# A change to a kernel

A Trainium2 kernel in raw Bass. Each change is traced through the code before it is run; then its result is given, and at the end why.

## The inputs

From the reference program:

~~~python
D_MODEL = 1024
BATCH = 1
SEQ = 256
DEPTH = 2
PLE_DIM = 256
N_EVEN = (DEPTH + 1) // 2
N_ODD = DEPTH // 2
DA_HEADS = 4
DA_HEAD_DIM = 64
DA_V_DIM = 2 * DA_HEAD_DIM
DA_QK_WIDTH = DA_HEADS * 2 * DA_HEAD_DIM
DA_WIDTH = DA_HEADS * DA_V_DIM
ROPE_THETA = 500000.0
ROT_DIM = DA_HEAD_DIM // 4
Q_BLOCK = 128
SC_WIDTH = 512
SC_WIDTH_CONV = 3
EVEN_IN_WIDTH = 3 * DA_QK_WIDTH // 2 * 2 // 2 * 0 + DA_QK_WIDTH * 2 + DA_WIDTH + 3 * SC_WIDTH
GM_WIDTH = D_MODEL
GM_GROUPS = 8
GM_GROUP_CH = GM_WIDTH // GM_GROUPS
GM_CHUNK = 128
D_FF = 2816
N_EXPERTS = 8
TOP_K = 2
MOE_BLOCK = 256
RMS_EPS = 1e-6
LN_EPS = 1e-5
HEAD_DIM = 64
D_MIX = D_MODEL
N_MIXERS = 4
N_GROUP_HEADS = D_MIX // (N_MIXERS * HEAD_DIM)
QB = 128
NEG = -1e30
TINY = 1e-30
BIG = 1e9
SWA_HEADS = N_GROUP_HEADS
SWA_KV_HEADS = 2
SWA_WINDOW = 128
MLA_HEADS = N_GROUP_HEADS
MLA_Q_RANK = 3 * D_MODEL // 16
MLA_KV_RANK = D_MODEL // 8
MLA_NOPE = 64
MLA_ROPE = 32
MLA_V = 64
ROPE_THETA_2 = 10000.0
NSA_CMP_LEN = 32
def setup_inputs(seed=0):
    out = dict(first_inputs(seed))
    for name, value in second_inputs(seed + 1).items():
        if name != "x":
            out[name + "_2"] = value
    return out
def setup_inputs(seed=0):
    import zlib
    import numpy as np
    out = dict(_drawn_inputs(seed))
    spreads = {}
    factors = {'ln_ple': 3.44,
     'c_ln_b': 4.944,
     'norm_mix_g_2': 8.0,
     'norm_mlp_g_2': 4.542,
     'b_ada_2': 2.674,
     'swa_sinks_2': 28.112,
     'mla_q_norm_g_2': 8.0,
     'mla_kv_norm_g_2': 8.0,
     'nsa_cmp_pos_k_2': 8.0,
     'nsa_cmp_pos_v_2': 31.15,
     'nsa_cmp_k_w1_2': 4.334,
     'nsa_cmp_k_w2_2': 4.198,
     'final_norm_g_2': 8.293}
    for name, (base, spread) in spreads.items():
        noise = np.random.default_rng([zlib.crc32(name.encode()), seed]).standard_normal(out[name].shape)
        drawn = base * np.exp(spread * noise) if base else spread * noise
        out[name] = jnp.asarray(drawn.astype(out[name].dtype))
    for name, factor in factors.items():
        out[name] = (out[name] * factor).astype(out[name].dtype)
    return out
~~~

## The kernel

This version passes the check below. Parts that the changes do not touch are left out, as marked.

~~~python
import math
from contextlib import ExitStack
import numpy as np
import concourse.bass as bass
from concourse import mybir
F32 = mybir.dt.float32
F32R = mybir.dt.float32r
I32 = mybir.dt.int32
U32 = mybir.dt.uint32
ALU = mybir.AluOpType
ACT = mybir.ActivationFunctionType
AX = mybir.AxisListType
P = 128
D = 1024
S = 256
KT = D // P
QB = S // P
BANK = 512
# ... lines 19 to 21 left out
PAIRS = 3
# ... lines 23 to 28 left out
NCMP = S // 16 - 1
RMS_EPS = 1e-6
# ... lines 31 to 45 left out
W_QK = 0
W_V = W_QK + 4
W_BCH = W_V + 2
W_OUT0 = W_BCH + 6
# ... lines 50 to 62 left out
def stream_order():
# ... lines 64 to 66 left out
    for n in range(SLOTS):
        if n in hosts:
            host, first, put = hosts[n], n, 0
        if host is not None:
# ... lines 71 to 88 left out
def buffers_of_halves():
    moe = range(2 * W_MOE, 2 * W_PLE1)
    buffer = [(m - moe.start) % MOE_PAIRS if m in moe else m % PAIRS for m in range(2 * SLOTS)]
    held, before = {}, []
# ... lines 93 to 97 left out
def reach(done):
    m = done
    while m < 2 * SLOTS and BEFORE[m] < done:
        m += 1
    return m
# ... lines 103 to 115 left out
COLS = {}
_at = 0
for _n, _w in [("gain", 80), ("subln", 1), ("conv", 12), ("invf", 1), ("bs", 8), ("router", 64),
# ... lines 119 to 123 left out
NCOLS = _at
FIRST_COLS = COLS["cmpw2"][0]
NORM_AT = {k: i for i, k in enumerate((0, 1, 2, 3, 5, 6, 7, 8, 9))}
GAINED_AT = {4: 0, 6: 4, 7: 8, 8: 12, 9: 16}
OWN_TILES, ACT_TILES = (0, 1, 4, 5), (2, 3, 6, 7)
SQUARES = (2, 3, 3, 3, 3, 2, 4, 3, 3, 3, 3)
# ... lines 130 to 136 stand in the diff
def mix_bank(block_layer, g):
    return 6 + g % 2 if block_layer is None else 6
def head_of(kind, u):
    return 2 * (u % 2) + u // 2 if kind in ("moba", "nsac", "nsas", "nsaw") else u
GROUP_BASE = [0, 4, 16]
# ... lines 142 to 145 left out
def build(nc, a, out):
    stream, consts, pos, lam_in, ln_rows, w_s, sinks, bada_rows, fin_row, x_in = (
        a[n] for n in ("stream", "consts", "pos", "lam", "ln_rows", "w_s", "sinks", "bada_rows", "fin_row", "x"))
    with ExitStack() as ctx:
# ... lines 150 to 153 left out
        ps = ctx.enter_context(nc.psum_tensor("ps", [P, 8, BANK], F32))
        ring = sb("ring", [P, RING, SLOT])
        w_hi = sb("w_hi", [P, PAIRS, HALF], F32R)
        w_lo = sb("w_lo", [P, PAIRS, HALF], F32R)
        x_hi = sb("x_hi", [P, KT, S], F32R)
        x_lo = sb("x_lo", [P, KT, S], F32R)
        h_hi = sb("h_hi", [P, 2, BANK], F32R)
        h_lo = sb("h_lo", [P, 2, BANK], F32R)
        resid = sb("resid", [P, QB, D])
        xT = sb("xT", [P, KT, S])
# ... lines 164 to 169 left out
        stat = sb("stat", [P, 16])
        neghalf = sb("neghalf", [P, 8])
        soft = sb("soft", [P, 4, 4, 4])
        csilu = sb("csilu", [P, KT])
# ... lines 174 to 178 left out
        sub8 = sb("sub8", [P, 1])
# ... lines 180 to 195 left out
        def col(name, a=0, n=None):
            lo, hi = COLS[name]
            return con[:, lo + a:(lo + a + n if n is not None else hi)]
        ident = col("ident")
        zqk = arena[:, 0:2048].rearrange("p (t s) -> p t s", s=S)
        zbch = arena[:, 2048:5120].rearrange("p (t s) -> p t s", s=S)
        v1 = arena[:, 5120:6144].rearrange("p (b n) -> p b n", b=QB)
        cos0, sin0 = arena[:, 6144:6400], arena[:, 6400:6656]
# ... lines 204 to 259 left out
        root_asked = sem("root_asked")
        root_ready = sem("root_ready")
# ... lines 262 to 277 left out
        roped = sem("roped")
# ... lines 279 to 289 left out
        catT_ready = sem("catT_ready")
        catT_hi = sem("catT_hi")
        catT_kept = sem("catT_kept")
# ... lines 293 to 369 left out
        def rep(ap, n):
            return ap.unsqueeze(1).broadcast_to([ap.shape[0], n, ap.shape[1]])
# ... lines 372 to 396 left out
        def _(pe):
# ... lines 398 to 405 left out
            def keep_warm(n, b):
                for _ in range(n):
                    pe.matmul(ps[:, b, :], x_hi[:, 6, 0:P], x_lo[:, 4:6, :].rearrange("p a s -> p (a s)"),
                              start=True, stop=True)
            def rowsT(k):
                def turn(t, f):
                    at = ps[:, 4 + f // 2, (f % 2) * S + t * P:(f % 2) * S + (t + 1) * P]
                    c = slice(f * P, (f + 1) * P)
                    return pe.transpose(at, (resid if k == 6 else rows)[:, t, c], ident)
# ... lines 415 to 419 left out
                for f in range(4):
                    turn(0, f)
                scaled(2)
                for f in range(KT):
                    if f == 4:
                        for late in range(4, KT):
                            turn(0, late)
                        scaled(3)
                    last = turn(1, f)
                    if f % 2:
                        last.then_inc(rowsT_ready, 1)
                if k != 4:
                    unsplit[0] = KT * NORM_AT[k]
            def x_tile(k):
                if unsplit[0] is not None:
                    pe.wait_ge(normed, unsplit[0] + k + 1)
                    if k == KT - 1:
                        unsplit[0] = None
            def feature_tile(m, b, i):
                w = half_slot(m, KT)
                for k in range(KT):
                    x_tile(k)
                    last = product(ps[:, b, i * S:(i + 1) * S], [v[:, k, :] for v in w],
                                   (x_hi[:, k, :], x_lo[:, k, :]), k == 0, k == KT - 1)
# ... lines 444 to 451 left out
            def row_tile(m, lhs, b0, start, stop):
                w = half_slot(m, 1)
                for t in range(QB):
                    row_part(w, t, lhs, b0, start, stop)
                    if t == 1:
                        row_end[0].then_inc(half_done, 1)
            def row_part(w, t, lhs, b0, start, stop):
                for h in range(2):
                    row_end[0] = product(ps[:, b0 + 2 * t + h, :], [v[:, t * P:(t + 1) * P] for v in lhs],
                                            [v[:, 0, h * BANK:(h + 1) * BANK] for v in w], start, stop)
            def last_rows(m, lhs, b0, start):
                w = []
                for t in range(QB):
                    for n in range(len(lhs)):
                        if t == 0:
                            w.append(half_slot(m + n, 1))
                        row_part(w[n], t, lhs[n], b0, start and n == 0, n == len(lhs) - 1)
                        if t == 1:
# ... lines 470 to 482 stand in the diff
                for k in range(KT):
                    if k == 4 and between is not None:
                        between()
                    if k % 2 == 0:
                        w = half_slot(2 * n0 + k // 2, 2)
                    for t in range(QB):
                        last = product(ps[:, b0 + t, :], [v[:, k, t * P:(t + 1) * P] for v in (x_hi, x_lo)],
                                       [v[:, k % 2, :] for v in w], k == 0, k == KT - 1)
                    if k % 2:
                        last.then_inc(half_done, 1)
            def cat_transpose(tiles_):
                for t in range(QB):
                    for half in range(tiles_ // 4):
# ... lines 496 to 499 left out
                        last.then_inc(catT_ready, 1)
            def attention_parts(layer):
                groups = attention_groups(layer)
                base = GROUP_BASE[0 if layer is None else layer + 1]
                def scores(i):
                    kind, qb, hg = groups[i]
                    g = base + i
                    b = score_bank(layer, g, i)
                    if i >= 1 and (layer is None or i <= TAIL):
                        pe.wait_ge(max_ready, g)
                    elif i >= 2:
                        pe.wait_ge(max_ready, g - 1)
                    kw = NCMP if kind == "nsac" else P * (qb + 1)
                    qs = slice(qb * P, (qb + 1) * P)
                    for u in range(4):
                        if kind == "diff":
                            r, h = 64 * (u // 2), 2 * hg + u % 2
                            q, k = zqk[r:r + 64, h, qs], zqk[r:r + 64, 4 + h, 0:kw]
                        elif kind == "swa":
                            r = 64 * (u // 2)
                            q, k = zT[r:r + 64, T_SWAQ + u % 2, qs], zT[r:r + 64, T_SWAK, 0:kw]
                        elif kind == "moba":
                            r = 64 * (u // 2)
                            q, k = zT[r:r + 64, T_MOBQ + u % 2, qs], zT[r:r + 64, T_MOBK + u % 2, 0:kw]
                        elif kind == "mla":
# ... lines 525 to 533 left out
                def transposes(i):
                    kind, qb, hg = groups[i]
# ... lines 536 to 538 left out
                    nkb = 1 if kind == "nsac" else qb + 1
# ... lines 540 to 546 left out
                def mix(i):
                    kind, qb, hg = groups[i]
# ... lines 549 to 598 left out
            def down(n, j, ready, first, final):
                pe.wait_ge(hid_ready, ready(j))
                lhs = [[v[:, j % 2, kk * S:(kk + 1) * S] for v in (h_hi, h_lo)] for kk in range(2)]
                if final:
                    last_rows(2 * n, lhs, 4, False)
                    return
                for kk in range(2):
                    row_tile(2 * n + kk, lhs[kk], 4, first and kk == 0, False)
# ... lines 607 to 617 left out
            def ada_columns(l, p0):
                for part in (p0, p0 + 1):
                    for f in range(KT):
                        c = KT * part + f
# ... lines 622 to 632 left out
            def rotations():
                pe.wait_ge(projT_kept, 4)
                pe.wait_ge(tables_in, 16)
                for t in range(8):
                    last = pe.matmul(ps[:, 4 + t // 2, (t % 2) * S:(t % 2 + 1) * S], col("rot0"), zqk[:, t, :],
# ... lines 638 to 640 left out
            value_rows(W_V, 0, rotations)
            def gate_tile(s, i):
                if i == 0 and s >= 2:
                    pe.wait_ge(projT_kept, 4 + s - 1)
                feature_tile(2 * (W_BCH + s) + i, 2 + s % 2, i)
            scores, transposes, mix = attention_parts(None)
            pe.wait_ge(roped, 1)
            pe.wait_ge(vrows_kept, 1)
# ... lines 649 to 664 stand in the diff
            swiglu(W_FFN0)
            def ple(layer, n0):
                row_product(n0, 0)
                pe.wait_ge(ple_split, layer + 1)
                last_rows(2 * (n0 + 4), [[v[:, 0, k * S:(k + 1) * S] for v in (h_hi, h_lo)] for k in range(2)], 4, True)
# ... lines 670 to 692 left out
            pe.wait_ge(catT_kept, 6)
# ... lines 694 to 696 left out
            for t in range(QB):
                for k in range(KT):
                    last = pe.matmul(ps[:, 0, t * 8:(t + 1) * 8], xT[:, k, t * P:(t + 1) * P],
                                     col("router", k * 8, 8), start=k == 0, stop=k == KT - 1)
# ... lines 701 to 717 left out
            def moe_up(m, k0, s, c0):
                w = half_slot(m, 2)
                for i in range(2):
                    k = k0 + i
                    last = product(ps[:, s % 2, :], [v[:, k, c0:c0 + P] for v in (x_hi, x_lo)],
                                   [v[:, i, :] for v in w], k == 0, k == KT - 1)
# ... lines 724 to 785 left out
            def expert(w, turn_, x):
# ... lines 787 to 800 left out
                def turn(j):
                    pe.wait_ge(w.hid_ready, e(J1, j + 1))
                    for i in range(2):
                        c = 256 * (j % 2) + i * P
                        last = pe.transpose(ps[:, 2, c:c + P], hid_rows[:, j % 2, i * P:(i + 1) * P], ident)
                    last.then_inc(w.hidT_ready, 1)
# ... lines 807 to 852 left out
            for l in range(2):
# ... lines 854 to 975 left out
                pe.wait_ge(catT_kept, 10 + 4 * l)
# ... lines 977 to 990 left out
        def _(dve):
            steps = [0]
            def link(ins):
                steps[0] += 1
                ins.then_inc(dve_step, 1)
                dve.wait_ge(dve_step, steps[0])
# ... lines 997 to 1015 left out
            def split_to(m_end):
                for m in range(split_at[0], min(m_end, split_end[0])):
                    if m % 2 == 0:
                        for slot in ada_before(m // 2):
                            fold(slot)
                    dve.wait_ge(hi_ready, m + 1)
                    a = m % 2 * HALF
                    hi, lo = half_buffer(m)
                    q = PLACE["work", m // 2]
                    dve.tensor_tensor(lo, ring[:, q % RING, a:a + HALF], hi.bitcast(F32), ALU.subtract)\
                        .then_inc(lo_ready, 1)
                    split_at[0] = m + 1
# ... lines 1028 to 1033 left out
            roots = [0]
            def root(src, n, scale, eps):
                dve.tensor_scalar(stat[:, 0:n], src, scale, eps, ALU.mult, ALU.add).then_inc(root_asked, 1)
                roots[0] += 1
                dve.wait_ge(root_ready, roots[0])
# ... lines 1039 to 1041 left out
            def ask_root(k, t):
# ... lines 1043 to 1048 left out
                elif t == 0:
                    if SQUARES[k] == 2:
                        link(dve.tensor_tensor_reduce(out=rows[:, 0, :], in0=resid[:, 0, :], in1=resid[:, 0, :],
                                                      scale=1.0, scalar=0.0, op0=ALU.mult, op1=ALU.add,
# ... lines 1053 to 1062 left out
                ins.then_inc(root_asked, 1)
# ... lines 1064 to 1066 left out
            def scale(k, t):
                dve.wait_ge(root_ready, asked[t])
# ... lines 1069 to 1084 left out
            def norm(k, gain, shift=None, next_half=None, before=None, between=None):
# ... lines 1086 to 1106 left out
                for f in range(KT):
                    for ahead_ in turns.get(f, ()):
                        modulate(ahead_)
                    dve.wait_ge(normed_hi, KT * NORM_AT[k] + (f + 1 if shift is not None else f // 2 * 2 + 2))
                    hi = x_hi[:, f, :].bitcast(F32)
# ... lines 1112 to 1121 left out
            def gain(k):
# ... lines 1123 to 1149 left out
            def attention_parts(layer):
                groups = attention_groups(layer)
                base = GROUP_BASE[0 if layer is None else layer + 1]
                def soften(i):
                    kind, qb, hg = groups[i]
# ... lines 1155 to 1159 left out
                    scale = 96.0 ** -0.5 if kind == "mla" else 0.125
# ... lines 1161 to 1165 left out
                    else:
                        table = {"swa": col("window", qb * S, kw), "nsac": col("nsac", qb * NCMP, NCMP)}
# ... lines 1168 to 1178 left out
                    if kind == "nsac":
                        dve.tensor_scalar(m, m, GUARD, -scale, ALU.max, ALU.mult).then_inc(max_ready, 1)
                    else:
                        dve.tensor_scalar(m, m, -scale, None, ALU.mult).then_inc(max_ready, 1)
                def finish(i):
                    kind, qb, hg = groups[i]
# ... lines 1185 to 1189 left out
                    w = P if kind == "diff" else 64
                    src = ps[:, mix_bank(layer, g), 0:4 * w].rearrange("p (u n) -> p u n", u=4)
                    if kind == "diff":
# ... lines 1193 to 1196 left out
                        link(dve.tensor_tensor(rows[:, qb, hg * S:(hg + 1) * S], xT[:, 0, :], xT[:, 1, :], ALU.add))
                        return
                    m0 = {"swa": 0, "mla": 256, "moba": 768}.get(kind, 512)
                    dst = rows[:, qb, m0:m0 + 256].rearrange("p (u n) -> p u n", u=4)
                    if kind.startswith("nsa"):
                        b = "csw".index(kind[3])
                        if (kind, qb) == ("nsas", 0):
                            dve.wait_ge(gates_ready, layer + 1)
                        link(dve.tensor_tensor(coef, rden, gates[:, qb, 4 * b:4 * b + 4], ALU.mult))
# ... lines 1206 to 1232 left out
            def hidden(j, ready, done, paired):
                split_to(2 * done + PAIRS)
# ... lines 1235 to 1237 left out
                if paired:
                    slots_done(done)
                    other = ps[:, 2 * p + 1, :]
                if hids[0]:
                    dve.wait_ge(hid_ready, hids[0])
# ... lines 1243 to 1248 stand in the diff
                    t, h = (n, 0) if count == 2 else (n // 2, n % 2)
                    at = slice(None), slice(4 * h, 4 * h + 4), slice(t * P, (t + 1) * P)
                    src = ps[:, 4 + 2 * t + h, :].rearrange("p (f s) -> p f s", f=4)
                    hi = x_hi[at].bitcast(F32)
                    if gain is None:
                        ins = dve.tensor_tensor(x_lo[at], src, hi, ALU.subtract)
                    else:
                        ins = dve.scalar_tensor_tensor(out=x_lo[at], in0=src, scalar=gain, in1=hi,
                                                       op0=ALU.mult, op1=ALU.subtract)
                    ins.then_inc(catT_kept, 1)
# ... lines 1259 to 1263 left out
            def scale_columns(l, i):
                dve.wait_ge(ada_taken, 2 * l + i + 1)
                dve.scalar_tensor_tensor(out=modg[:, i, :], in0=ada[:, 16 * i + 8:16 * i + 16], scalar=1.0,
                                         in1=gain(6 + 2 * l + i), op0=ALU.add, op1=ALU.mult).then_inc(modg_ready, 1)
# ... lines 1268 to 1272 left out
            scale(0, 0)
            norm(0, gain(0), next_half=1)
            split_to(PAIRS + 1)
# ... lines 1276 to 1281 left out
            split_to(PAIRS + 2)
# ... lines 1283 to 1292 left out
            split_to(PAIRS + 4)
            for i in range(2):
                link(dve.tensor_tensor_reduce(out=rows[:, 0, 0:64], in0=lamv[:, 128 * i:128 * i + 64],
                                              in1=lamv[:, 128 * i + 64:128 * i + 128], scale=1.0, scalar=0.0,
                                              op0=ALU.mult, op1=ALU.add, accum_out=lam[:, i:i + 1]))
            dve.memset(lam[:, 4:8], 1.0).then_inc(lam_asked, 1)
            split_to(2 * W_V + PAIRS)
            dve.wait_ge(lam_exp, 1)
            link(dve.tensor_tensor(lam[:, 0:1], lam[:, 3:4], lam[:, 2:3], ALU.subtract))
            link(dve.tensor_scalar(lam[:, 0:1], lam[:, 0:1], -LAMBDA_INIT, None, ALU.add))
            for i in (6, 7):
                dve.tensor_copy(lam[:, i:i + 1], lam[:, 0:1])
            link(dve.tensor_scalar(sub8[:, :], col("subln"), 1.0 - LAMBDA_INIT, None, ALU.mult))
            dve.wait_ge(tables_in, 16)
            dve.wait_ge(rot_ready, 1)
# ... lines 1308 to 1329 stand in the diff
                                                       scalar=col("conv", 3 * i + tap, 1), in1=zh[:, i, lag:S],
                                                       op0=ALU.mult, op1=ALU.add)
                    link(ins)
            soften, finish = attention_parts(None)
            soften(0)
            for i in range(4):
                split_to(reach(2 * (W_BCH + i)))
                if i >= 1:
# ... lines 1338 to 1366 stand in the diff
            norm(1, gain(1), next_half=2 * (W_OUT0 + 4) + 2)
            for j in range(J1):
                hidden(j, lambda j: j + 1, W_FFN0 + swiglu_up(j) + 1, True)
            def split_ple(layer):
                split(h_hi[:, 0, :], h_lo[:, 0, :], col("ple", 2 * S * layer, 2 * S)).then_inc(ple_split, 1)
            add_branch(2, W_FFN0 + 3 * J1)
            norm(2, gain(2), next_half=2 * W_PLE0 + 1)
            split_ple(0)
            def ple(layer, k, last=None):
# ... lines 1376 to 1378 left out
                for t in range(QB):
# ... lines 1380 to 1383 left out
                    for half in range(2):
# ... lines 1385 to 1389 left out
                        if last is not None and half == 1:
# ... lines 1391 to 1394 left out
                scale(k, 0)
# ... lines 1396 to 1399 left out
            norm(3, gain(3), next_half=2 * W_CIN + 1, between=both_columns)
# ... lines 1401 to 1403 left out
            for t in range(QB):
# ... lines 1405 to 1409 left out
                link(dve.tensor_copy(stat[:, 8 + t:9 + t], mv[:, t, 1:2]))
            root(stat[:, 8:10], 2, 1.0, LN_EPS)
            dve.wait_ge(ln_in, 16 * 3)
            for t in range(QB):
                link(dve.tensor_scalar(v_rows[:, t, :], v_rows[:, t, :], mv[:, t, 0:1], stat[:, t:t + 1],
                                       ALU.subtract, ALU.mult))
# ... lines 1416 to 1427 left out
            keep_cat(4, 2)
            add_branch(4, W_COUT + 4, first_half=1)
            norm(4, gain(4))
# ... lines 1431 to 1477 left out
            def take(w, counts, c0=0):
                for h in range(2):
                    dve.wait_ge(w.gathered_hi, counts[h])
                    f = slice(4 * h, 4 * h + 4)
                    dve.tensor_tensor(x_lo[:, f, c0:c0 + P], ps[:, 6 + h, :].rearrange("p (f c) -> p f c", f=4), x_hi[:, f, c0:c0 + P].bitcast(F32),
                                      ALU.subtract).then_inc(w.gathered_lo, 1)
            def moe_lo(s):
                dve.wait_ge(moe.hidT_hi, s + 1)
                c = 256 * (s % 2)
                dve.tensor_tensor(h_lo[:, s % 2, 0:256], ps[:, 2, c:c + 256], h_hi[:, s % 2, 0:256].bitcast(F32),
                                  ALU.subtract).then_inc(moe.hidT_lo, 1)
# ... lines 1489 to 1525 left out
            def expert(w, turn, x, at):
                def e(per, plus):
                    return turn * (2 * per) + (x * per + plus)
                def ahead(halves):
                    for m in range(at[0], min(x * EH + halves + PAIRS, BODY)):
                        dve.wait_ge(w.hi_ready, turn * BODY + (2 * w.first + m + 1))
                        a = m % 2 * HALF
                        dve.tensor_tensor(w_lo[:, m % PAIRS, :], ring[:, m // 2 % RING, a:a + HALF],
                                          w_hi[:, m % PAIRS, :].bitcast(F32), ALU.subtract).then_inc(w.lo_ready, 1)
                        at[0] = m + 1
                def lo(j):
                    dve.wait_ge(w.hidT_hi, e(J1, j + 1))
                    c = 256 * (j % 2)
                    dve.tensor_tensor(h_lo[:, j % 2, 0:256], ps[:, 2, c:c + 256], h_hi[:, j % 2, 0:256].bitcast(F32),
                                      ALU.subtract).then_inc(w.hidT_lo, 1)
# ... lines 1541 to 1681 left out
        def _(act):
            steps = [0]
            def link(ins):
                steps[0] += 1
                ins.then_inc(act_step, 1)
                act.wait_ge(act_step, steps[0])
            split_at, split_end = [0], [2 * W_PLE1]
            def split_to(m_end):
                for m in range(split_at[0], min(m_end, split_end[0])):
                    q, a = PLACE["work", m // 2], m % 2 * HALF
                    act.wait_ge(landed[q % RING], 16 * (q // RING + 1))
                    if BEFORE[m] >= 0:
                        act.wait_ge(half_done, BEFORE[m] + 1)
                    act.activation(half_buffer(m)[0], ring[:, q % RING, a:a + HALF], ACT.Copy).then_inc(hi_ready, 1)
                    split_at[0] = m + 1
# ... lines 1697 to 1699 left out
            def square(src, junk, n):
                act.activation(junk, src, ACT.Square, accum_out=stat[:, n:n + 1]).then_inc(squared, 1)
# ... lines 1702 to 1723 left out
            def norm_hi(k, splits=None, between=None):
# ... lines 1725 to 1737 left out
                for f in range(KT):
                    if k < 6:
                        ins = act.activation(x_hi[:, f, :], tile_(f), ACT.Copy, scale=col("gain", 8 * k + f, 1))
                    else:
# ... lines 1742 to 1747 left out
                        ins = act.activation(x_hi[:, f, :], xT[:, f, :], ACT.Copy)
# ... lines 1749 to 1757 left out
            def keep_tiles(dst, count, n0, first=0):
                for s in range(first, count):
                    slots_done(n0 + s + 1)
                    act.activation(dst[:, 2 * s:2 * s + 2, :].rearrange("p a s -> p (a s)"),
                                   ps[:, s % 4, :], ACT.Copy).then_inc(projT_kept, 1)
            def keep_input(n0, s):
# ... lines 1764 to 1766 left out
                if t != T_KC:
                    ins = act.activation(zT[:, t:t + 2, :], src, ACT.Copy)
                else:
                    for half, to in ((0, 0), (0, 1), (1, 0), (1, 1)):
                        t = (T_KC, T_VC)[half]
                        ins = act.activation(zT[64 * to:64 * to + 64, t:t + 2, :],
                                             src[64 * half:64 * half + 64], ACT.Copy)
                ins.then_inc(projT_kept, 1)
            def attention_parts(layer):
                groups = attention_groups(layer)
                base = GROUP_BASE[0 if layer is None else layer + 1]
                def exps(i):
                    kind, qb, hg = groups[i]
                    g = base + i
                    kw = NCMP if kind == "nsac" else P * (qb + 1) + (kind == "swa")
                    act.wait_ge(max_ready, g + 1)
                    for u in range(4):
                        o = head_of(kind, u)
                        sc = score[:, g % 2, u, 0:kw]
                        ins = act.activation(sc, sc, ACT.Exp, bias=soft[:, g % 4, 0, u:u + 1],
                                             scale=96.0 ** -0.5 if kind == "mla" else 0.125,
                                             accum_out=soft[:, g % 4, 1, o:o + 1])
                    ins.then_inc(exp_ready, 1)
                def keep(i):
                    kind, qb, hg = groups[i]
                    g = base + i
                    nkb = 1 if kind == "nsac" else qb + 1
# ... lines 1794 to 1797 left out
                    act.activation(probT[0:kp, g % 2, 0:4 * nkb, :].rearrange("p a b -> p (a b)"),
                                   bank(4, 2)[0:kp, 0:4 * nkb * P], ACT.Copy).then_inc(probT_kept, 1)
                return exps, keep
            def attention_rest(parts, first, count):
                exps, keep = parts
                for i in range(first, count):
# ... lines 1804 to 1809 stand in the diff
                    t, half = (n, 0) if count == 2 else (n // 2, n % 2)
                    act.activation(x_hi[:, 4 * half:4 * half + 4, t * P:(t + 1) * P],
                                   ps[:, 4 + 2 * t + half, :].rearrange("p (f s) -> p f s", f=4),
                                   ACT.Copy, scale=1.0 if gain is None else gain).then_inc(catT_hi, 1)
            def activations(j, done, func, paired):
                slots_done(done)
# ... lines 1816 to 1819 left out
            keep_tiles(zqk, 4, W_QK)
            act.wait_ge(angles_ready, 1)
            act.activation(sin0, ang, ACT.Sin).then_inc(sines_ready, 1)
            act.activation(cos0, turns, ACT.Sin).then_inc(sines_ready, 1)
            act.wait_ge(lam_asked, 1)
            act.activation(lam[:, 2:4], lam[:, 0:2], ACT.Exp).then_inc(lam_exp, 1)
            slots_done(W_V + 2)
            act.activation(v1.rearrange("p b n -> p (b n)"), bank(0, 2), ACT.Copy).then_inc(vrows_kept, 1)
            def keep_gate_tile(s):
                slots_done(W_BCH + s + 1)
                t = BCH_TILE[s]
                act.activation(zbch[:, t:t + 2, :].rearrange("p a s -> p (a s)"), ps[:, 2 + s % 2, :], ACT.Copy)\
                    .then_inc(projT_kept, 1)
            exps, keep = attention_parts(None)
            exps(0)
            for i in range(4):
                split_to(reach(2 * (W_BCH + i)))
                keep(i)
                split_to(reach(2 * (W_BCH + i) + 1))
                if i + 1 < 4:
# ... lines 1840 to 1847 stand in the diff
            norm_hi(1, 2 * (W_OUT0 + 4) + PAIRS)
            for j in range(J1):
                activations(j, W_FFN0 + swiglu_up(j) + 1, ACT.Silu, True)
            def ple(layer):
                slots_done((W_PLE0, W_PLE1)[layer] + 4)
                for b in range(4):
                    act.activation(rows[:, b // 2, (b % 2) * BANK:(b % 2 + 1) * BANK], ps[:, b, :], ACT.Sigmoid)\
                        .then_inc(ple_gated, 1)
            def keep_gates(l, banks):
                for n in range(4):
                    act.wait_ge(gates_summed, 4 * l + n + 1)
                    act.activation(grow[:, n // 2, n % 2 * BANK:(n % 2 + 1) * BANK], ps[:, banks[n], :], ACT.Copy)\
                        .then_inc(gates_kept, 1)
            split_to(2 * W_PLE0 + 1)
            norm_hi(2, 2 * W_PLE0 + PAIRS, lambda: keep_gates(0, (0, 1, 2, 3)))
            ple(0)
            split_to(2 * W_CIN + 1)
            norm_hi(3, 2 * W_CIN + PAIRS)
# ... lines 1866 to 1876 left out
            keep_cat(4, 2)
            split_to(2 * (W_COUT + 4) + 1)
            square_rows(4, 2 * (W_COUT + 4) + PAIRS)
# ... lines 1880 to 1882 left out
            def take(w, counts, c0=0):
                for h in range(2):
                    act.wait_ge(w.gather_ready, counts[h])
                    f = slice(4 * h, 4 * h + 4)
                    act.activation(x_hi[:, f, c0:c0 + P], ps[:, 6 + h, :].rearrange("p (f c) -> p f c", f=4), ACT.Copy)\
                        .then_inc(w.gathered_hi, 1)
            def moe_hi(s):
                act.wait_ge(moe.hidT_ready, s + 1)
                c = 256 * (s % 2)
                act.activation(h_hi[:, s % 2, 0:256], ps[:, 2, c:c + 256], ACT.Copy).then_inc(moe.hidT_hi, 1)
            def keep_y(e):
                slots_done(down_slot(e * J1 + J1 - 1) + 1)
                for h in range(2):
                    act.activation(y_hi[:, h * BANK:(h + 1) * BANK], ps[:, 4 + h, :], ACT.Copy).then_inc(moe.y_kept, 1)
            def moe_step(s):
# ... lines 1898 to 1901 left out
                if s >= 1:
                    split_to(reach(2 * (n + 1)))
# ... lines 1904 to 1906 left out
                if j == 5:
                    act.wait_ge(moe.selT_ready, e + 1)
                    act.activation(pickT, ps[:, 3, 0:256], ACT.Copy).then_inc(moe.selT_kept, 1)
# ... lines 1910 to 1917 left out
            def expert(w, turn, x, at):
                def e(per, plus):
                    return turn * (2 * per) + (x * per + plus)
                def ahead(halves):
                    for m in range(at[0], min(x * EH + halves + PAIRS, BODY)):
# ... lines 1923 to 1925 left out
                        if m >= PAIRS:
                            act.wait_ge(w.done, turn * BODY + (2 * w.first + m + 1 - PAIRS))
# ... lines 1928 to 1930 left out
                def done(halves):
                    ahead(halves)
                    act.wait_ge(w.done, turn * BODY + (2 * w.first + x * EH + halves))
                ahead(0)
                def hi(j):
                    act.wait_ge(w.hidT_ready, e(J1, j + 1))
                    c = 256 * (j % 2)
                    act.activation(h_hi[:, j % 2, 0:256], ps[:, 2, c:c + 256], ACT.Copy).then_inc(w.hidT_hi, 1)
# ... lines 1939 to 1968 left out
            for l in range(2):
# ... lines 1970 to 1979 left out
                act.activation(v2.rearrange("p b n -> p (b n)"), bank(4, 2), ACT.Copy).then_inc(vrows_kept, 1)
# ... lines 1981 to 1987 left out
                def keep_queries():
                    act.wait_ge(half_done, h0 + 2 * B_SMALL + 1)
                    act.activation(qm.rearrange("p h s -> p (h s)"), bank(2, 2), ACT.Copy).then_inc(mlaheads_kept, 1)
# ... lines 1991 to 1994 left out
                def keep_values():
                    act.wait_ge(half_done, h0 + 2 * B_SMALL + 2)
                    act.activation(vm.rearrange("p b n -> p (b n)"), bank(2), ACT.Copy).then_inc(mlaheads_kept, 1)
# ... lines 1998 to 2001 left out
                def keep_columns():
                    act.wait_ge(cmpT_ready, l + 1)
                    act.activation(hidc[:, :, 0:NCMP], ps[:, 7, 0:32].rearrange("p (v n) -> p v n", v=2)[:, :, 0:NCMP],
                                   ACT.Copy).then_inc(cmpact_ready, 1)
                def keep_blocks():
                    act.wait_ge(cmp_ready, l + 1)
                    link(act.activation(kcmp[:, 0:NCMP], ps[:, 7, 32:32 + NCMP], ACT.Copy))
                    act.activation(vcmp[0:NCMP, :], ps[0:NCMP, 7, 64:128], ACT.Copy).then_inc(cmp_kept, 1)
# ... lines 2010 to 2038 left out
        def _(pool):
            pool.memset(neghalf[:, :], -0.5).then_inc(pool_step, 1)
            pool.wait_ge(pool_step, 1)
            roots = [0]
            def root(at, w):
                pool.wait_ge(root_asked, roots[0] + 1)
                pool.tensor_tensor(stat[:, at:at + w], stat[:, at:at + w], neghalf[:, 0:w], ALU.pow)\
                    .then_inc(root_ready, 1)
                roots[0] += 1
# ... lines 2048 to 2052 left out
            pool.wait_ge(roped, 1)
# ... lines 2054 to 2090 left out
def lay_out(i):
# ... lines 2092 to 2116 left out
    for l in range(2):
# ... lines 2118 to 2130 left out
        sq = z["swaq"]
# ... lines 2132 to 2247 left out
~~~

## The check

Each version is built for the chip and then run in the instruction-level simulator with its race detector on. The run must end, and the outputs must be finite and agree with the reference within bounds. A version can fail by a data race, a semaphore race, a deadlock, NaN or inf, wrong values, a read of memory that it has not written, or a refusal by the build. The simulator fills memory that was never written with NaN and refuses most reads of bytes that still belong to an earlier tile.

## Change 1, to the kernel above

~~~diff
--- before.py
+++ after.py
@@ -130,7 +130,7 @@
 NORMS = ["mix0", "ffn0", "ple0", "mix1", "ffn1", "ple1", "b0mix", "b0mlp", "b1mix", "b1mlp"]
 def attention_groups(block_layer):
     if block_layer is None:
-        return [("diff", qb, hg) for qb in range(QB) for hg in range(2)]
+        return [("diff", qb, hg) for hg in range(2) for qb in range(QB)]
     return [(kind, qb, 0) for kind in ("swa", "moba", "nsas", "nsaw", "mla", "nsac") for qb in range(QB)]
 def score_bank(block_layer, g, i):
     return 0 if block_layer is None or i <= TAIL else 2 * (g % 2)
@@ -470,13 +470,18 @@
                             row_end[0].then_inc(half_done, 1)
                     if t == 0:
                         row_end[0].then_inc(first_rows, 1)
+            def cat_of_heads(v, k):
+                return v[:, k // 2, k % 2 * S:(k % 2 + 1) * S]
             def row_product(n0, b0, branch=False, at_four=None):
                 whole = KT - 3 if branch else KT
                 for k in range(whole):
                     if k == 4 and at_four is not None:
                         at_four()
                     x_tile(k)
-                    row_tile(2 * n0 + k, (x_hi[:, k, :], x_lo[:, k, :]), b0, k == 0, k == KT - 1)
+                    lhs = (x_hi[:, k, :], x_lo[:, k, :])
+                    if at_four is not None and k < 4:
+                        lhs = (cat_of_heads(h_hi, k), cat_of_heads(h_lo, k))
+                    row_tile(2 * n0 + k, lhs, b0, k == 0, k == KT - 1)
                 if branch:
                     last_rows(2 * n0 + whole, [(x_hi[:, k, :], x_lo[:, k, :]) for k in range(whole, KT)], b0, False)
             def value_rows(n0, b0=4, between=None):
@@ -649,16 +654,19 @@
             scores(0)
             for i in range(4):
                 gate_tile(i, 0)
+                if i == 1:
+                    pe.wait_ge(roped, 2)
                 if i + 1 < 4:
                     scores(i + 1)
                 transposes(i)
                 gate_tile(i, 1)
                 mix(i)
-            for s in (4, 5):
-                for i in range(2):
-                    gate_tile(s, i)
+            gate_tile(4, 0)
+            gate_tile(4, 1)
+            gate_tile(5, 0)
             pe.wait_ge(heads_ready, 1)
             cat_transpose(4)
+            gate_tile(5, 1)
             pe.wait_ge(catT_kept, 2)
             row_product(W_OUT0, 4, branch=True, at_four=lambda: pe.wait_ge(conv_ready, 1))
             rowsT(1)
@@ -1243,6 +1251,14 @@
                 link(dve.tensor_tensor(ff[:, 2, :], acth[:, p, :], other, ALU.mult))
                 split(h_hi[:, p, :], h_lo[:, p, :], ff[:, 2, :]).then_inc(hid_ready, 1)
                 hids[0] += 1
+            def keep_heads(gain):
+                for t in range(QB):
+                    dve.wait_ge(catT_hi, t + 1)
+                    hi, lo = (v[:, :, :].rearrange("p a (b s) -> p (a b) s", b=2)[:, :, t * P:(t + 1) * P]
+                              for v in (h_hi, h_lo))
+                    dve.scalar_tensor_tensor(out=lo, in0=ps[:, 4 + 2 * t, :].rearrange("p (f s) -> p f s", f=4),
+                                             scalar=gain, in1=hi.bitcast(F32), op0=ALU.mult, op1=ALU.subtract)\
+                        .then_inc(catT_kept, 1)
             def keep_cat(count, before, gain=None):
                 for n in range(count):
                     dve.wait_ge(catT_hi, before + n + 1)
@@ -1308,22 +1324,31 @@
             dve.wait_ge(sines_ready, 2)
             rot = bank(4, 4).rearrange("p (t s) -> p t s", s=S)
             rtmp = rows[:, :, :].rearrange("p b (t s) -> p (b t) s", s=S)
-            link(dve.tensor_tensor(rtmp, rot, rep(sin0, 8), ALU.mult))
+            def heads_of(v, j):
+                return v.rearrange("p (a h) s -> p a h s", a=2)[:, :, 2 * j:2 * j + 2, :]
+            def table(v):
+                return rep(v, 4).rearrange("p (a h) s -> p a h s", a=2)
+            def turn_sines(j):
+                link(dve.tensor_tensor(heads_of(rtmp, j), heads_of(rot, j), table(sin0), ALU.mult))
+            def turn(j):
+                z = heads_of(zqk, j)
+                link(dve.tensor_tensor(z, z, table(cos0), ALU.mult))
+                dve.tensor_tensor(z, z, heads_of(rtmp, j), ALU.add).then_inc(roped, 1)
+            turn_sines(0)
             split_to(2 * W_V + PAIRS + 1)
-            link(dve.tensor_tensor(zqk, zqk, rep(cos0, 8), ALU.mult))
-            split_to(2 * W_V + PAIRS + 2)
-            dve.tensor_tensor(zqk, zqk, rtmp, ALU.add).then_inc(roped, 1)
+            turn(0)
+            turn_sines(1)
             split_to(reach(2 * W_BCH))
             zb, zc, zh = zbch[:, 0:4, :], zbch[:, 4:8, :], zbch[:, 8:12, :]
-            def convolve(j, splits):
+            def gate_branch(j):
                 dve.wait_ge(projT_kept, 4 + 2 * j + 2)
                 pair = slice(2 * j, 2 * j + 2)
                 link(dve.tensor_tensor(zc[:, pair], zc[:, pair], zh[:, pair], ALU.mult))
                 for i in range(2 * j, 2 * j + 2):
                     ins = dve.tensor_scalar(zh[:, i, :], zc[:, i, :], col("conv", 3 * i + 2, 1), None, ALU.mult)
                 link(ins)
+            def convolve(j):
                 for tap in (1, 0):
-                    split_to(splits[tap])
                     lag = 2 - tap
                     for i in range(2 * j, 2 * j + 2):
                         ins = dve.scalar_tensor_tensor(out=zh[:, i, lag:S], in0=zc[:, i, 0:S - lag],
@@ -1338,29 +1363,39 @@
                     finish(i - 1)
                 if i + 1 < 4:
                     soften(i + 1)
+                if i == 0:
+                    turn(1)
+                elif i == 2:
+                    gate_branch(0)
+                elif i == 3:
+                    convolve(0)
                 split_to(reach(2 * (W_BCH + i) + 1))
-                if i == 3:
-                    convolve(0, (0, 0))
+            gate_branch(1)
             finish(3)
             heads = rows[:, :, 0:512].rearrange("p b (h n) -> p b h n", h=4)
             sq = xT[:, 0:4, :].rearrange("p (b a) (h n) -> p b (a h) n", b=2, h=2)
             for t in range(QB):
-                link(dve.tensor_tensor(sq[:, t], heads[:, t], heads[:, t], ALU.mult))
+                ins = dve.tensor_tensor(sq[:, t], heads[:, t], heads[:, t], ALU.mult)
+            link(ins)
+            split_to(reach(2 * (W_BCH + 4)))
             link(dve.tensor_reduce(stat[:, 8:16], sq.rearrange("p b h n -> p (b h) n"), AX.X, ALU.add))
-            root(stat[:, 8:16], 8, 1.0 / P, RMS_EPS)
+            dve.tensor_scalar(stat[:, 0:8], stat[:, 8:16], 1.0 / P, RMS_EPS, ALU.mult, ALU.add).then_inc(root_asked, 1)
+            roots[0] += 1
+            split_to(reach(2 * (W_BCH + 4) + 1))
+            dve.wait_ge(root_ready, roots[0])
             for t in range(QB):
                 ins = dve.tensor_tensor(heads[:, t], heads[:, t], bc(stat[:, 4 * t:4 * t + 4], P), ALU.mult)
                 if t == 0:
                     link(ins)
             ins.then_inc(heads_ready, 1)
             split_to(reach(2 * (W_BCH + 5)))
-            convolve(1, (0, 0))
+            keep_heads(sub8[:, 0:1])
+            split_to(reach(2 * (W_BCH + 5) + 1))
+            convolve(1)
             split_to(reach(2 * (W_BCH + 6)))
-            keep_cat(2, 0, sub8[:, 0:1])
-            split_to(reach(2 * W_OUT0 + 1))
             dve.wait_ge(projT_kept, 10)
             link(dve.tensor_tensor(zh, zh, zb, ALU.mult))
-            split_to(reach(2 * W_OUT0 + 2))
+            split_to(reach(2 * W_OUT0 + 1))
             split(x_hi[:, 4:8, :], x_lo[:, 4:8, :], zh).then_inc(conv_ready, 1)
             dve.wait_ge(csilu_ready, 1)
             add_branch(1, W_OUT0 + 4, first_half=1)
@@ -1804,6 +1839,12 @@
                     keep(i)
                     if i + 2 < count:
                         exps(i + 2)
+            def keep_heads(gain):
+                for t in range(QB):
+                    act.wait_ge(catT_ready, t + 1)
+                    act.activation(h_hi[:, :, :].rearrange("p a (b s) -> p (a b) s", b=2)[:, :, t * P:(t + 1) * P],
+                                   ps[:, 4 + 2 * t, :].rearrange("p (f s) -> p f s", f=4),
+                                   ACT.Copy, scale=gain).then_inc(catT_hi, 1)
             def keep_cat(count, before, gain=None):
                 for n in range(count):
                     act.wait_ge(catT_ready, before + n + 1)
@@ -1840,8 +1881,9 @@
                     exps(i + 1)
                 keep_gate_tile(i)
             keep_gate_tile(4)
+            split_to(reach(2 * (W_BCH + 5)))
+            keep_heads(sub8[:, 0:1])
             keep_gate_tile(5)
-            keep_cat(2, 0, sub8[:, 0:1])
             act.wait_ge(bias_clear, 1)
             act.dma_start(acc_gates[0:1, :], bada_rows[0:1, :]).then_inc(bada_in, 16)
             split_to(2 * (W_OUT0 + 4) + 1)
~~~

### Trace

1. The hunks, in order.
 - `attention_groups(None)` is reordered: (qb0,hg0), (qb1,hg0), (qb0,hg1), (qb1,hg1).
 - `row_product` takes its stationary operand for k<4 from `h_hi`/`h_lo` when `at_four` is given.
 - PE waits `roped` 2 at i==1, and `gate_tile(5, 1)` moves after `cat_transpose(4)`.
 - DVE gains `keep_heads`, which writes `h_lo`, reads banks 4 and 6 and increments `catT_kept`.
 - DVE rope becomes two halves through `rows`, `zqk` and PSUM banks 4 to 7; `roped` now rises twice; `convolve` is split.
 - The DVE loop and tail are rearranged: one link for two squares, an inlined root, moved splits.
 - ACT gains `keep_heads`, which writes `h_hi` and increments `catT_hi`, placed before `keep_gate_tile(5)`.

2. Does each score group read rotated tiles? `heads_of(zqk, j)` takes tiles 2j, 2j+1, 4+2j, 5+2j: {0,1,4,5} for j=0 and {2,3,6,7} for j=1. `scores` uses `h = 2 * hg + u % 2` and `4 + h`. Groups 0 and 1 (hg 0) need the first set, and groups 2 and 3 the second. `scores(0)` follows `roped` 1, and `scores(2)`, issued in trip i=1, follows `pe.wait_ge(roped, 2)`. Closed.

3. Is `rtmp` overwritten before `turn(1)`? `rtmp` lies in `rows`, and its j=1 tiles are columns 512 to 1023 of both blocks. `finish` writes `rows[:, qb, hg * S:(hg + 1) * S]`, columns 0 to 511. Besides, `turn(1)` is issued at i=0, before `finish(0)` at i=1. Closed.

4. Does PE overwrite the rotation PSUM that `turn_sines(1)` still reads after `roped` is 1? It reads banks 5 and 7. `scores(0)` uses banks from 0, `gate_tile(0, 0)` bank 2. Probability transposes use banks 4 and 5 and mix uses 6 and 7. Those operands go through `exps(0)`, which waits `max_ready` 1 from `soften(0)`, and `soften(0)` follows the linked `turn_sines(1)`. The waits at the head of `transposes` are left out, but the `exp_ready` chain feeds them. The unsynchronised-bank error in the Trainium skill's PSUM page is therefore not reached by the printed order.

5. Operands: `heads_of` has free shape [2,2,256], and `table` is a broadcast of the same shape with zero steps on two axes. Three free dims suit the three-3-D-pattern tensor_tensor layout. One input is PSUM at most. The rearrange of the stride-0 axis splits 4 into 2 by 2, which is a plain split.

6. Can `roped` 2 deadlock? PE at i=1 passes `gate_tile(1, 0)` (half 14), then waits. DVE reaches `turn(1)` after `soften(1)`, which needs `scores(1)`, issued at i=0. Half 14 is within `reach(12)`: with three buffers half 14 needs half 11 done, so `reach(12)` is 15, and DVE splits that before `soften(0)`. No cycle.

7. The removed `split_to(2 * W_V + PAIRS + 2)` is 13. The following `split_to(reach(2 * W_BCH))` covers it, and `value_rows` ends at half 11, covered by `split_to(12)`.

8. Pool still has `pool.wait_ge(roped, 1)`. That formerly followed every rope read; now `cos0`, `sin0` and half of `rtmp` are still read after value 1. Does Pool write those bytes? Lines 2054 to 2090 are left out, so the printed lines show no such write. It stays an open risk and no finding.

9. Gate branch: `gate_branch(0)` at i=2 waits `projT_kept` 6, that is s=0,1. ACT reaches `keep_gate_tile(1)` after `exps(2)`, fed by `soften(2)` at DVE i=1; halves 14 and 15 were split by then. `gate_branch(1)` waits 8: s=2,3. Half 19 is covered by `reach(18)`=21 at i=3, before the wait; `keep(3)` needs `exps(3)`, fed by `soften(3)` at i=2. Taps are linked in `convolve`, and `gate_branch` links its last instruction before the taps. No stall, no missing order.

10. Tail splits: `reach(19)`=22 covers halves 20 and 21 for s=4. `split_to(reach(20))` adds 22 for `gate_tile(5, 0)`; `split_to(reach(21))` adds 23, which needs half_done 21 from `gate_tile(4, 0)`. PE gets there without `heads_ready`. ACT's high parts: `keep_gate_tile(4)` waits for half_done 22, reachable, and the high parts have reached 25 before `keep_heads`. DVE's waits up to hi_ready 25 are thus met before `catT_hi` is wanted. PE then has half 23 for `gate_tile(5, 1)`. DVE's `reach(23)`=26 needs half_done 23, given by `gate_tile(5, 0)`; ACT can take half 25 after `keep_heads`. No cycle.

11. End of the branch: `reach(24)`=27 gives halves 24 to 26; `reach(25)`=28 adds 27 after the first row tile. PE needs `catT_kept` 2 for that tile and `conv_ready` only at k=4. `conv_ready` then follows `projT_kept` 10, given after `gate_tile(5, 1)`. This closes.

12. Does the moved `gate_tile(5, 1)` read an overwritten `x_hi`? The concatenated heads now land in `h_hi`, so x tiles 0 to 3 survive; tiles 4 to 7 are written after `dve.wait_ge(projT_kept, 10)`. Closed.

13. Indexing of heads: `"p a (b s) -> p (a b) s"` puts f at a=f//2, b=f%2 with 256 columns each. `cat_of_heads(v, k)` reads `v[:, k // 2, k % 2 * S:...]`, identical. ACT writes columns t*128 of each, DVE subtracts the same view, PE waits `catT_kept` 2. `h_hi` is reused by `hidden(0)`, after `add_branch(1, ...)` and `norm(1, ...)`, hence after the product. Other callers passing `at_four` are not among the printed lines.

14. PSUM of the tail: cat goes to banks 4 and 6 and `gate_tile(5, 1)` to bank 3. DVE reads bank 4+2t only after ACT's `catT_hi` t+1, so both readers are never in one bank together. The second start in bank 3 clears bits only, and the first half's group is complete; the Trainium skill says data is kept.

15. One link for two squares: both are on DVE and the increment sits on the later one; ScalarE and VectorE queues are strict FIFO in the Trainium skill's PSUM page, and `sq[:, 0]` is separated from the reduce by that whole instruction and its wait. The inlined root does the same increment, `roots[0] += 1` and wait; Pool's in-place `stat[:, 0:8]` is met by `root_ready` before use.

16. Weighing: the printed orders close on values, semaphores and progress. The riskiest new access is the late read of `cos0` and `rtmp` in `turn(1)`, closed for PE by `pe.wait_ge(roped, 2)` and for `rows` by disjoint columns, with the Pool wait at 1 the remaining doubt (a data race if Pool reuses the tables). The forecast is a pass, with moderate confidence.

Verdict before the run: it passes the check (chance of passing: 60 in 100).

### Result

The version passed the check. It also gave the right result on a Trainium2 chip.

## Why change 1 passed

A near version failed with a data race:

~~~text
RaceCondition: Single-core race (core 0)
WRITE(x_hi) without proper synchronization with prior op READ(x_hi) which is PE instruction #603, but this WRITE is only synchronized with PE instructions through #596.
Prior Instruction I-2223 :  PE Matmult out=[dt.float32@ps_set+1792:[[4096, 128], [1, 256]]] in=[dt.float32r@x_hi_set:[[2048, 128], [1, 256]], dt.float32r@w_lo_set+2048:[[3072, 128], [1, 128]]] start_tensor_calc=False stop_tensor_calc=False tile_size=(128, 128) tile_position=(0, 0) 
[cut]
~~~

From that version to this one:

~~~diff
--- before.py
+++ after.py
@@ -471,4 +471,6 @@
                     if t == 0:
                         row_end[0].then_inc(first_rows, 1)
+            def cat_of_heads(v, k):
+                return v[:, k // 2, k % 2 * S:(k % 2 + 1) * S]
             def row_product(n0, b0, branch=False, at_four=None):
                 whole = KT - 3 if branch else KT
@@ -477,5 +479,8 @@
                         at_four()
                     x_tile(k)
-                    row_tile(2 * n0 + k, (x_hi[:, k, :], x_lo[:, k, :]), b0, k == 0, k == KT - 1)
+                    lhs = (x_hi[:, k, :], x_lo[:, k, :])
+                    if at_four is not None and k < 4:
+                        lhs = (cat_of_heads(h_hi, k), cat_of_heads(h_lo, k))
+                    row_tile(2 * n0 + k, lhs, b0, k == 0, k == KT - 1)
                 if branch:
                     last_rows(2 * n0 + whole, [(x_hi[:, k, :], x_lo[:, k, :]) for k in range(whole, KT)], b0, False)
@@ -1247,4 +1252,12 @@
                 split(h_hi[:, p, :], h_lo[:, p, :], ff[:, 2, :]).then_inc(hid_ready, 1)
                 hids[0] += 1
+            def keep_heads(gain):
+                for t in range(QB):
+                    dve.wait_ge(catT_hi, t + 1)
+                    hi, lo = (v[:, :, :].rearrange("p a (b s) -> p (a b) s", b=2)[:, :, t * P:(t + 1) * P]
+                              for v in (h_hi, h_lo))
+                    dve.scalar_tensor_tensor(out=lo, in0=ps[:, 4 + 2 * t, :].rearrange("p (f s) -> p f s", f=4),
+                                             scalar=gain, in1=hi.bitcast(F32), op0=ALU.mult, op1=ALU.subtract)\
+                        .then_inc(catT_kept, 1)
             def keep_cat(count, before, gain=None):
                 for n in range(count):
@@ -1377,5 +1390,5 @@
             ins.then_inc(heads_ready, 1)
             split_to(reach(2 * (W_BCH + 5)))
-            keep_cat(2, 0, sub8[:, 0:1])
+            keep_heads(sub8[:, 0:1])
             split_to(reach(2 * (W_BCH + 5) + 1))
             convolve(1)
@@ -1827,4 +1840,10 @@
                     if i + 2 < count:
                         exps(i + 2)
+            def keep_heads(gain):
+                for t in range(QB):
+                    act.wait_ge(catT_ready, t + 1)
+                    act.activation(h_hi[:, :, :].rearrange("p a (b s) -> p (a b) s", b=2)[:, :, t * P:(t + 1) * P],
+                                   ps[:, 4 + 2 * t, :].rearrange("p (f s) -> p f s", f=4),
+                                   ACT.Copy, scale=gain).then_inc(catT_hi, 1)
             def keep_cat(count, before, gain=None):
                 for n in range(count):
@@ -1864,5 +1883,5 @@
             keep_gate_tile(4)
             split_to(reach(2 * (W_BCH + 5)))
-            keep_cat(2, 0, sub8[:, 0:1])
+            keep_heads(sub8[:, 0:1])
             keep_gate_tile(5)
             act.wait_ge(bias_clear, 1)
~~~

The place most easily broken is `gate_tile(5, 1)`, which now comes after `cat_transpose(4)` on PE while still reading all eight `x_hi` tiles. It holds because ACT's `keep_heads` writes `h_hi`, DVE's writes `h_lo`, and `row_product` reads them through `cat_of_heads`. The later write to `x_hi[:, 4:8, :]` follows `dve.wait_ge(projT_kept, 10)`, so tiles 4 to 7 also stay intact until `gate_tile(5, 1)` has read them.

The near version called `keep_cat(2, 0, sub8[:, 0:1])` there. Its ACT part writes `x_hi` tiles 0 to 3 after `catT_ready` alone, which PE raises before `gate_tile(5, 1)`. The message names the read: `ps_set+1792` is 3 × 512 + 256, bank 3 second half; `w_lo_set+2048` is buffer 2, and half 23 leaves 2 modulo 3. That is `gate_tile(5, 1)` at tile 0. The only write to `x_hi` that the differing lines remove is the one in ACT's `keep_cat`; the message has the write ordered only through #596 while the read is #603.

In the kernel before the change, `keep_gate_tile(5)`, with `slots_done(W_BCH + s + 1)`, stood ahead of `keep_cat` on ACT, and both parts of gate 5 preceded the transposes on PE. The rule, from code and message: a wait orders a write only behind reads issued before its increment.

The trace in hindsight. The forecast was right, and step 12 decided it: "the concatenated heads now land in `h_hi`, so x tiles 0 to 3 survive". Step 13 confirmed the layout. The recounts agree: `reach(22)` is 25, half 23 uses buffer 2, and `gate_tile(5, 1)` uses bank 3.

Step 8's Pool doubt is settled for this version in the simulator: no race was reported, and the chip run gave the right result, though that alone does not prove order. Step 16 ranked that doubt above the `x_hi` overwrite, which is where the near version broke. Steps 4, 8 and 10 leaned on omitted lines: the head of `transposes`, the Pool body, and ACT's `slots_done`.

To carry over. When a product is moved behind a transpose whose completion releases a copy, check whether that copy's destination overlaps the operands the moved product still reads; the transpose's increment does not cover reads issued after it.
